# A change to a kernel

A Trainium2 kernel in Tile. Each change is traced through the code before it is run; then its result is given, and at the end why.

## The inputs

From the reference program:

~~~python
D_MODEL = 1024
BATCH = 1
SEQ = 256
DEPTH = 1
PLE_DIM = 256
MIX_WIDTH = D_MODEL
GDN_WIDTH = MIX_WIDTH // 2
HGRN_WIDTH = MIX_WIDTH - GDN_WIDTH
HEAD_DIM = 128
GDN_HEADS = GDN_WIDTH // HEAD_DIM
HGRN_HEADS = HGRN_WIDTH // HEAD_DIM
CONV_WIDTH = 4
GDN_CHUNK = 64
HGRN_CHUNK = 16
D_FF = 4 * D_MODEL
EPS = 1e-6
OFF_GDN_QKV = 0
OFF_GDN_Z = OFF_GDN_QKV + 3 * GDN_WIDTH
OFF_GDN_A = OFF_GDN_Z + GDN_WIDTH
OFF_GDN_B = OFF_GDN_A + GDN_HEADS
OFF_HG_F = OFF_GDN_B + GDN_HEADS
OFF_HG_I = OFF_HG_F + HGRN_WIDTH
OFF_HG_Q = OFF_HG_I + HGRN_WIDTH
OFF_HG_G = OFF_HG_Q + HGRN_WIDTH
IN_COLS = OFF_HG_G + HGRN_WIDTH
N_META = 16
D_MIX = D_MODEL
D_SC = D_MIX // 2
D_CF = D_MIX - D_SC
N_GROUPS_SC = 8
N_GROUPS_CF = 8
SC_WIDTH = 3
CF_WIDTH = 31
D_IN = 3 * D_SC + 2 * D_CF
PEER_HEADS = 8
PEER_N_KEYS = 128
PEER_N_EXPERTS = PEER_N_KEYS * PEER_N_KEYS
PEER_D_KEY = 256
PEER_D_HALF = PEER_D_KEY // 2
PEER_TOPK = 16
PEER_CHUNK = 256
_drawn_inputs = setup_inputs
def setup_inputs(seed=0):
    out = dict(first_inputs(seed))
    for name, value in second_inputs(seed + 1).items():
        if name != "x":
            out[name + "_2"] = value
    return out
def setup_inputs(seed=0):
    import zlib
    import numpy as np
    out = dict(_drawn_inputs(seed))
    spreads = {}
    factors = {'gdn_a_log': 3.465,
     'gdn_dt_bias': 7.044,
     'gdn_norm': 3.982,
     'hgrn_norm': 3.323,
     'post_mix_norm': 2.894,
     'pre_mlp_norm': 3.158,
     'post_mlp_norm': 9.367,
     'ple_norm': 17.365,
     'norm_mix_g_2': 3.244,
     'cf_conv_b_2': 10.276,
     'cf_ln_g_2': 26.144,
     'cf_ln_b_2': 25.012,
     'out_norm_g_sc_2': 29.18,
     'out_norm_g_cf_2': 25.795,
     'norm_ffn_g_2': 19.804,
     'final_norm_g_2': 8.018}
    for name, (base, spread) in spreads.items():
        noise = np.random.default_rng([zlib.crc32(name.encode()), seed]).standard_normal(out[name].shape)
        drawn = base * np.exp(spread * noise) if base else spread * noise
        out[name] = __import__('jax').numpy.asarray(drawn.astype(out[name].dtype))
    for name, factor in factors.items():
        out[name] = (out[name] * factor).astype(out[name].dtype)
    return out
~~~

## The kernel

This version passes the check below. Parts that the changes do not touch are left out, as marked.

~~~python
from contextlib import ExitStack
import concourse.bass as bass
import concourse.tile as tile
from concourse import mybir
from concourse._compat import with_exitstack
import concourse._compat as _compat
def _warn_once_fixed(msg, *args, **kwargs):
    pass
_compat.warn_once_per_call_stack = _warn_once_fixed
_compat.log.warn_once_per_call_stack = _warn_once_fixed
FT = mybir.dt.float32
BF = mybir.dt.bfloat16
# ... lines 13 to 15 left out
OP = mybir.AluOpType
AX = mybir.AxisListType
P = 128
T = 256
D = 1024
KT = D // P
EPS = 1e-6
NEG = -3.0e38
N_META = 16
TM = T + N_META
DBG = None
@with_exitstack
def body(ctx: ExitStack, tc: tile.TileContext, A, out):
    nc = tc.nc
    V, S, G, PE = nc.vector, nc.scalar, nc.gpsimd, nc.tensor
    def dbg(name, t, view=lambda o: o):
        if DBG is not None and name in DBG:
            nc.sync.dma_start(view(DBG[name]), t)
# ... lines 34 to 44 stand in the diff
    for c in range(2):
# ... lines 46 to 57 stand in the diff
    upper = consts.tile([P, P], FT, name="upper")
# ... lines 59 to 65 left out
    gnorm = consts.tile([P, P], FT, name="gnorm")
    hnorm = consts.tile([P, P], FT, name="hnorm")
    at = {}
    with ExitStack() as st:
        tp_ = st.enter_context(pool("init"))
        ji = tp_.tile([P, P], I32, name="ji")
        G.iota(ji, pattern=[[1, P]], base=0, channel_multiplier=-1)
        V.tensor_scalar(ident, ji, 0.0, None, op0=OP.is_equal)
        rowsrc = [("pre_mix_norm", 8), ("pre_mlp_norm", 8), ("norm_mix_g_2", 8), ("norm_ffn_g_2", 8),
# ... lines 75 to 80 left out
        for name, n in rowsrc:
            a = A[name]
            nc.scalar.dma_start(rows[0][r:r + n, :], bass.AP(tensor=a.tensor, offset=a.offset, ap=[[P, n], [1, P]]))
            at[name] = (0, r)
            r += n
        a = A["cf_conv_w_2"]
        nc.scalar.dma_start(rows[1][:124, :], bass.AP(tensor=a.tensor, offset=a.offset, ap=[[P, 124], [1, P]]))
        at["cf_conv_w_2"] = (1, 0)
        nc.scalar.dma_start(adt[:, 0:4], bc(A["gdn_a_log"], 4))
        nc.scalar.dma_start(adt[:, 4:8], bc(A["gdn_dt_bias"], 4))
# ... lines 91 to 97 stand in the diff
        V.tensor_scalar(negm, upper, 1.0, 1.0e30, op0=OP.subtract, op1=OP.mult)
        strict = tp_.tile([P, P], FT, name="strict")
        V.tensor_scalar(strict, ji, 0.0, None, op0=OP.is_gt)
        ii = tp_.tile([P, P], I32, name="ii")
        jj = tp_.tile([P, P], I32, name="jj")
        G.iota(ii, pattern=[[1, P]], base=0, channel_multiplier=0)
        G.iota(jj, pattern=[[0, P]], base=0, channel_multiplier=1)
        xj = tp_.tile([P, P], I32, name="xj")
        V.tensor_tensor(xj, ii, jj, op=OP.bitwise_xor)
        xf = tp_.tile([P, P], FT, name="xf")
        V.tensor_tensor(xf, xj, strict, op=OP.mult)
# ... lines 109 to 114 left out
        G.iota(iota16, pattern=[[1, 16]], base=0, channel_multiplier=0, allow_small_or_imprecise_dtypes=True)
    def col(name, i, n=1):
        b, r0 = at[name]
# ... lines 118 to 144 stand in the diff
            if g is None:
                S.copy(d, pt[:, :m, :np_])
# ... lines 147 to 182 stand in the diff
    uhalo = carry.tile([P, 4, 30], FT, name="uhalo")
    xhalo = carry.tile([P, 4, 2], FT, name="xhalo")
    ea = carry.tile([P, 4], FT, name="ea")
    lb = carry.tile([P, 4], FT, name="lb")
# ... lines 187 to 196 stand in the diff
            def conv(blk, ps):
# ... lines 198 to 202 left out
                S.copy(q[:, 3:], ps)
# ... lines 204 to 206 left out
                V.tensor_scalar(y, q[:, 0:P], col("gdn_conv", blk), None, op0=OP.mult)
                for k in range(1, 4):
                    V.scalar_tensor_tensor(y, q[:, k:k + P], col("gdn_conv", k * 12 + blk), y,
# ... lines 210 to 222 stand in the diff
                    S.activation(z[:, :260], ps[:, :260], AF.Silu)
                else:
# ... lines 225 to 241 stand in the diff
        S.activation(beta, a["ab"][:, 4:8], AF.Sigmoid)
# ... lines 243 to 246 left out
        S.activation(u, u, AF.Exp, scale=-1.0)
        S.activation(u, u, AF.Ln, bias=1.0)
        V.scalar_tensor_tensor(u, t, 0.0, u, op0=OP.max, op1=OP.add)
        gdec = mp.tile([P, 4], FT, name="gdec")
# ... lines 251 to 267 stand in the diff
            else:
                xn = mp.tile([P, 4, P], FT, name="vb")
                V.tensor_tensor(xn, pt, head4(beta), op=OP.mult)
            nat.append(xn)
# ... lines 272 to 288 stand in the diff
        S.copy(gs, gcR)
        kbT = m2.tile([P, 4, P], FT, name="kbT", tag="t4")
        V.tensor_tensor(kbT, bR, knT, op=OP.mult)
        gd = m2.tile([P, 4, P], FT, name="gd", tag="t4")
        V.tensor_tensor(gd, gs, over4(ident), op=OP.mult)
        gc = mp.tile([P, 4], FT, name="gc")
        V.tensor_reduce(gc, gd, axis=AX.X, op=OP.add)
        dt = mp.tile([P, 4, P], FT, name="dt")
# ... lines 297 to 308 stand in the diff
        V.tensor_tensor(qkd, qk, dt, op=OP.mult)
        X = m2.tile([P, 4, P], FT, name="X", tag="X")
# ... lines 311 to 317 stand in the diff
        S.copy(Tm, pt)
# ... lines 319 to 350 stand in the diff
            kt = mp.tile([P, 4], FT, name="kt")
# ... lines 352 to 358 stand in the diff
        else:
            eg = mp.tile([P, 4], FT, name="eg")
# ... lines 361 to 372 stand in the diff
            S.copy(vn, pu)
# ... lines 374 to 386 stand in the diff
            V.tensor_sub(lb, lgt, lgt)
# ... lines 388 to 392 left out
            V.tensor_scalar(olb, lb, -1.0, 1.0, op0=OP.mult, op1=OP.add)
        kT = mp.tile([P, 4, P], FT, name="kT")
# ... lines 395 to 401 stand in the diff
        S.activation(X_, X_, AF.Exp, scale=-1.0)
        S.activation(X_, X_, AF.Ln, bias=1.0)
        V.scalar_tensor_tensor(ca, fT, 0.0, X_, op0=OP.min, op1=OP.subtract)
        K_ = fT
        V.tensor_scalar(K_, fT, -1.0, 80.0, op0=OP.mult, op1=OP.min)
        S.activation(K_, K_, AF.Exp)
        V.tensor_tensor(K_, K_, head4(lb), op=OP.mult)
        S.activation(X_, K_, AF.Ln, bias=1.0)
# ... lines 410 to 416 stand in the diff
        for l in range(7):
# ... lines 418 to 422 left out
            cL, cR = halves(cc)
            xL, xR = halves(X_)
            S.activation(xL, cL, AF.Exp)
# ... lines 426 to 455 stand in the diff
                PE.matmul(po[:, b, :], Q_[:, b, :], S1h[:, b, :], start=False, stop=True)
        V.tensor_copy(o, po)
# ... lines 458 to 539 stand in the diff
        with ExitStack() as mx:
            mp = mx.enter_context(pool("cv"))
            m2 = mx.enter_context(pool("cv2", 2))
            x2 = mp.tile([P, KT, W], FT, name="x2")
# ... lines 544 to 551 stand in the diff
                V.memset(uc[:, :, :14], 0.0)
# ... lines 553 to 559 stand in the diff
                V.tensor_scalar(cf[:, b, :], uc[:, b, 0:P], col("cf_conv_w_2", b), col("cf_conv_b_2", b),
                                op0=OP.mult, op1=OP.add)
# ... lines 562 to 571 stand in the diff
                else:
# ... lines 573 to 579 stand in the diff
            sc = mp.tile([P, 4, P], FT, name="sc")
            def conv3(b, ps):
                V.tensor_scalar(sc[:, b, :], xv[:, b, 0:P], col("sc_conv_w_2", b), None, op0=OP.mult)
                for k in range(1, 3):
# ... lines 584 to 592 stand in the diff
                V.tensor_scalar(o, ps[:, :P], scale, bias, op0=OP.mult, op1=OP.add)
                return o
            def part_rstd(src):
                sq = mp.tile([P, 4, P], FT, name="sqc")
                V.tensor_mul(sq, src, src)
                ms = part_sum(sq, 1.0 / 512, EPS)
                S.activation(ms, ms, AF.Sqrt)
# ... lines 600 to 606 stand in the diff
            V.tensor_tensor(cf, cf, over4(rs), op=OP.mult)
            for b in range(4):
                S.activation(cf[:, b, :], cf[:, b, :], AF.Silu, scale=col("cf_ln_g_2", b), bias=col("cf_ln_b_2", b))
            for i, (src, gn) in enumerate(((sc, "out_norm_g_sc_2"), (cf, "out_norm_g_cf_2"))):
                rs = part_rstd(src)
                V.tensor_tensor(src, src, over4(rs), op=OP.mult)
# ... lines 613 to 651 stand in the diff
                S.copy(sc, ps[:, :2 * P].rearrange("p (s n) -> p s n", s=2))
# ... lines 653 to 663 left out
                V.tensor_tensor(cand, v16[:, 0, :][:, :, None].to_broadcast([P, 16, 16]),
                                v16[:, 1, :][:, None, :].to_broadcast([P, 16, 16]), op=OP.add)
# ... lines 666 to 675 left out
                for s in range(2):
# ... lines 677 to 690 left out
                    V.tensor_reduce(es, eq, axis=AX.X, op=OP.add)
# ... lines 692 to 755 stand in the diff
        "cf_conv_w_2", "cf_conv_b_2", "cf_ln_g_2", "cf_ln_b_2", "out_norm_g_sc_2", "out_norm_g_cf_2", "w_out_2",
        "norm_ffn_g_2", "peer_w_q_2", "peer_sub_keys_2", "peer_u_2", "peer_v_2", "final_norm_g_2"]
def kernel(**inputs):
# ... lines 759 to 763 left out
    for name in _INS:
        a = np.ascontiguousarray(inputs[name])
        arrays[f"in_{name}_dram"] = a
        args[name] = nc.dram_tensor(f"in_{name}_dram", a.shape, mybir.dt.from_np(a.dtype), kind="ExternalInput").ap()
    out = nc.dram_tensor("out_0_dram", (1, T, D), FT, kind="ExternalOutput").ap()
# ... lines 769 to 772 left out
~~~

## The check

Each version is built for the chip and then run in the instruction-level simulator with its race detector on. The run must end, and the outputs must be finite and agree with the reference within bounds. A version can fail by a data race, a semaphore race, a deadlock, NaN or inf, wrong values, a read of memory that it has not written, or a refusal by the build. The simulator fills memory that was never written with NaN and refuses most reads of bytes that still belong to an earlier tile. Tile gives a tile its slot at its first write; tiles of one tag take their slots in the order in which the code first writes them, while other ready work may be reordered; a deadlock over slots is found when the kernel is built.

## Change 1, to the kernel above

~~~diff
--- before.py
+++ after.py
@@ -34,11 +34,19 @@
     def pool(name, bufs=1, side="left"):
         return tc.tile_pool(name=name, bufs=bufs, side=side, reuse_waits="tile")
     consts = ctx.enter_context(pool("consts"))
-    small = ctx.enter_context(pool("small", 2))
     resid = ctx.enter_context(pool("resid"))
-    pmm = ctx.enter_context(tc.tile_pool(name="pmm", bufs=4, space=bass.MemoryType.PSUM))
-    ptp = ctx.enter_context(tc.tile_pool(name="ptp", bufs=2, space=bass.MemoryType.PSUM))
-    pva = ctx.enter_context(tc.tile_pool(name="pva", bufs=1, space=bass.MemoryType.PSUM))
+    def psum(name, bufs, cx=ctx):
+        return cx.enter_context(tc.tile_pool(name=name, bufs=bufs, space=bass.MemoryType.PSUM))
+    class Stream:
+        def __init__(self, name, pmm, ptp=None, small=None, scratch=None, ring=None, xp=None):
+            self.pmm, self.ptp, self.small, self.scratch, self.ring, self.xp = pmm, ptp, small, scratch, ring, xp
+            self.name = name
+        def mm(self, shape=(P, 512)):
+            return self.pmm.tile(list(shape), FT, name="mm" + self.name, tag="mm")
+        def tp(self):
+            if self.ptp is None:
+                return self.mm((P, 4, P))
+            return self.ptp.tile([P, 4, P], FT, name="tp" + self.name, tag="tp")
     def bc(ap, n):
         return bass.AP(tensor=ap.tensor, offset=ap.offset, ap=[[0, P], [1, n]])
     h = []
@@ -46,12 +54,14 @@
         t = resid.tile([P, D], FT, name=f"h{c}")
         nc.sync.dma_start(t, A["x"][0, c * P:(c + 1) * P, :])
         h.append(t)
-    w2p = ctx.enter_context(pool("w2", 4, "right"))
+    w2p = ctx.enter_context(pool("w2", 3, "right"))
     w1ctx = ctx.enter_context(ExitStack())
-    w1p = w1ctx.enter_context(pool("w1", 5, "right"))
-    wring = [w1p, w2p]
-    def load_w(c, w, c0, n, kt=KT, k0=0):
-        t = wring[c].tile([P, kt, n], FT, name="w", tag="w")
+    w1p = w1ctx.enter_context(pool("w1", 3, "right"))
+    p0mm, p0tp, p1mm = psum("p0mm", 2), psum("p0tp", 1), psum("p1mm", 2)
+    mixps = ctx.enter_context(ExitStack())
+    pg, ph = psum("pg", 2, mixps), psum("ph", 1, mixps)
+    def load_w(Z, w, c0, n, kt=KT, k0=0):
+        t = Z.ring.tile([P, kt, n], FT, name="w", tag="w")
         nc.sync.dma_start(t, w.rearrange("(k p) n -> p k n", p=P)[:, k0:k0 + kt, c0:c0 + n])
         return t
     ident = consts.tile([P, P], FT, name="ident")
@@ -91,7 +101,7 @@
         nc.scalar.dma_start(gnorm, bc(A["gdn_norm"], P))
         nc.scalar.dma_start(hnorm, bc(A["hgrn_norm"], P))
         for i in range(2):
-            pt = ptp.tile([P, P], FT, name="ptc", tag="tp")
+            pt = p0tp.tile([P, 4, P], FT, name="ptc", tag="tp")[:, 0, :]
             PE.transpose(pt, rows[i], ident)
             V.tensor_copy(cols[i], pt)
         V.tensor_scalar(upper, ji, 0.0, None, op0=OP.is_ge)
@@ -118,27 +128,39 @@
         return cols[b][:, r0 + i:r0 + i + n]
     pr = ctx.enter_context(pool("peer"))
     carry = ctx.enter_context(pool("carry"))
-    xpool = ctx.enter_context(pool("xT", 2))
-    aout = ctx.enter_context(pool("aout", 2))
+    st = []
+    for c in range(2):
+        st.append(Stream(str(c), (p0mm, p1mm)[c], (p0tp, None)[c],
+                         small=ctx.enter_context(pool(f"small{c}", 2)),
+                         scratch=ctx.enter_context(pool(f"scratch{c}", 2 - c)),
+                         ring=(w1p, w2p)[c], xp=ctx.enter_context(pool(f"xT{c}", 2 - c))))
+    ain = ctx.enter_context(pool("ain", 2))
+    aout1 = ctx.enter_context(pool("aout1"))
+    mixctx = ctx.enter_context(ExitStack())
+    Zg = Stream("g", pg, small=mixctx.enter_context(pool("smallg", 2)))
+    Zh = Stream("h", ph, small=mixctx.enter_context(pool("smallh", 2)))
+    mixp, mix2 = mixctx.enter_context(pool("mp")), mixctx.enter_context(pool("m2", 2))
+    a0ctx = ctx.enter_context(ExitStack())
+    aouts = [a0ctx.enter_context(pool("aout0")), aout1]
     def gain(pl, name, tag, n=D):
-        t = pl.tile([P, n], FT, name=tag)
+        t = pl.tile([P, n], FT, name="gain", tag=tag)
         nc.sync.dma_start(t, bc(A[name], n))
         return t
-    def rsqrt_of(ss, n, scale, np_=P):
-        t = small.tile([P, n], FT, name="rs", tag=f"rs{n}")
+    def rsqrt_of(Z, ss, n, scale, np_=P):
+        t = Z.small.tile([P, n], FT, name="rs", tag=f"rs{n}")
         G.tensor_scalar(t[:np_], ss[:np_], scale, EPS, op0=OP.mult, op1=OP.add)
-        r_ = small.tile([P, n], FT, name="rr", tag=f"rr{n}")
+        r_ = Z.small.tile([P, n], FT, name="rr", tag=f"rr{n}")
         G.tensor_tensor(r_[:np_], t[:np_], mhalf[:np_, :n], op=OP.pow)
         return r_
-    def row_rstd(x, pl, n=D, np_=P):
-        jk = pl.tile([P, n], FT, name="jk", tag="jk", bufs=1)
-        ss = small.tile([P, 1], FT, name="ss", tag="ss")
+    def row_rstd(Z, x, n=D, np_=P):
+        jk = Z.scratch.tile([P, n], FT, name="jk", tag="jk")
+        ss = Z.small.tile([P, 1], FT, name="ss", tag="ss")
         S.activation(jk[:np_], x, AF.Square, accum_out=ss[:np_])
-        return rsqrt_of(ss, 1, 1.0 / n, np_)
-    def transpose_in(dst, x, n, g=None, np_=P, c0=0):
+        return rsqrt_of(Z, ss, 1, 1.0 / n, np_)
+    def transpose_in(Z, dst, x, n, g=None, np_=P, c0=0):
         for k0 in range(0, n, 4):
             m = min(4, n - k0)
-            pt = ptp.tile([P, 4, P], FT, name="pt", tag="tp")
+            pt = Z.tp()
             for k in range(m):
                 PE.transpose(pt[:, k, :np_], x[:np_, (k0 + k) * P:(k0 + k + 1) * P], ident[:np_, :np_])
             d = dst[:, k0:k0 + m, c0:c0 + np_]
@@ -147,36 +169,34 @@
             else:
                 V.tensor_tensor(d, pt[:, :m, :np_],
                                 g[:, k0:k0 + m][:, :, None].to_broadcast([P, m, np_]), op=OP.mult)
-    def norm_T(dst, x, pl, gname, np_=P, c0=0):
-        r_ = row_rstd(x[:np_], pl, np_=np_)
-        xs = pl.tile([P, D], FT, name="xs", tag="jk", bufs=1)
+    def norm_T(Z, dst, x, gname, np_=P, c0=0):
+        r_ = row_rstd(Z, x[:np_], np_=np_)
+        xs = Z.scratch.tile([P, D], FT, name="xs", tag="jk")
         V.tensor_scalar(xs[:np_], x[:np_], r_[:np_], None, op0=OP.mult)
-        transpose_in(dst, xs, KT, g=col(gname, 0, 8), np_=np_, c0=c0)
-    def nat512(c, xT, w, c0):
-        ps = pmm.tile([P, 512], FT, name="ps", tag="mm")
+        transpose_in(Z, dst, xs, KT, g=col(gname, 0, 8), np_=np_, c0=c0)
+    def nat512(Z, xT, w, c0):
+        ps = Z.mm()
         for kh in range(2):
-            wt = load_w(c, w, c0, 512, kt=4, k0=kh * 4)
+            wt = load_w(Z, w, c0, 512, kt=4, k0=kh * 4)
             for k in range(4):
                 PE.matmul(ps, xT[:, kh * 4 + k, :], wt[:, k, :], start=kh + k == 0, stop=kh * 4 + k == 7)
         return ps
-    def trans_blocks(c, xT, w, c0, nb, n, evac):
+    def trans_blocks(Z, xT, w, c0, nb, n, evac):
         for b0 in range(0, nb, 2):
-            wt = load_w(c, w, c0 + b0 * P, 2 * P)
+            wt = load_w(Z, w, c0 + b0 * P, 2 * P)
             for b in range(2):
-                ps = pmm.tile([P, 512], FT, name="ps", tag="mm")
+                ps = Z.mm()
                 for k in range(KT):
                     PE.matmul(ps[:, :n], wt[:, k, b * P:(b + 1) * P], xT[:, k, :n], start=k == 0, stop=k == KT - 1)
                 evac(b0 + b, ps[:, :n])
-    def post_norm_add(y, c, pl, gt):
-        r_ = row_rstd(y, pl)
+    def post_norm_add(Z, y, c, gt):
+        r_ = row_rstd(Z, y)
         V.scalar_tensor_tensor(y, y, r_, gt, op0=OP.mult, op1=OP.mult)
         V.tensor_add(h[c], h[c], y)
     def head4(ap):
         return ap[:, :, None].to_broadcast([P, 4, P])
     def over4(ap):
         return ap[:, None, :].to_broadcast([P, 4, P])
-    def psum4(name):
-        return pmm.tile([P, 4, P], FT, name=name, tag="mm")
     S1 = carry.tile([P, 4, P], FT, name="S1")
     S1h = carry.tile([P, 4, P], FT, name="S1h")
     halo = carry.tile([P, 12, 3], FT, name="halo")
@@ -187,10 +207,11 @@
     olb = carry.tile([P, 4], FT, name="olb")
     def stage_in(c):
         o = {}
-        with ExitStack() as mx:
-            m2 = mx.enter_context(pool("ain", 2))
-            xT = xpool.tile([P, KT, P], FT, name="xT", tag="xT")
-            norm_T(xT, h[c], m2, "pre_mix_norm")
+        Z = st[c]
+        if True:
+            m2, aout = ain, aouts[c]
+            xT = Z.xp.tile([P, KT, P], FT, name="xT", tag="xT")
+            norm_T(Z, xT, h[c], "pre_mix_norm")
             w_in = A["w_in"][0]
             cv = aout.tile([P, 3, 4, P], FT, name="cv")
             cur = {}
@@ -210,13 +231,13 @@
                                            op0=OP.mult, op1=OP.add)
                 if blk % 4 == 3:
                     S.activation(cv[:, blk // 4], cv[:, blk // 4], AF.Silu)
-            trans_blocks(c, xT, w_in, 0, 12, P, conv)
+            trans_blocks(Z, xT, w_in, 0, 12, P, conv)
             o["cv"] = cv
             z = aout.tile([P, 512], FT, name="z")
             ab = aout.tile([P, 8], FT, name="ab")
             for i in (1, 0):
-                wt = load_w(c, w_in, 1536 + 260 * i, 260)
-                ps = pmm.tile([P, 512], FT, name="ps", tag="mm")
+                wt = load_w(Z, w_in, 1536 + 260 * i, 260)
+                ps = Z.mm()
                 for k in range(KT):
                     PE.matmul(ps[:, :260], xT[:, k, :], wt[:, k, :], start=k == 0, stop=k == KT - 1)
                 if i == 0:
@@ -225,17 +246,18 @@
                     V.tensor_copy(ab, ps[:, 252:260])
                     S.activation(z[:, 260:], ps[:, :252], AF.Silu)
             fT = aout.tile([P, 4, P], FT, name="fT")
-            trans_blocks(c, xT, w_in, 2056, 4, P, lambda b, ps: V.tensor_copy(fT[:, b, :], ps))
+            trans_blocks(Z, xT, w_in, 2056, 4, P, lambda b, ps: V.tensor_copy(fT[:, b, :], ps))
             qT = aout.tile([P, 4, P], FT, name="qT")
-            trans_blocks(c, xT, w_in, 3080, 4, P, lambda b, ps: S.activation(qT[:, b, :], ps, AF.Silu))
+            trans_blocks(Z, xT, w_in, 3080, 4, P, lambda b, ps: S.activation(qT[:, b, :], ps, AF.Silu))
             iN = aout.tile([P, 512], FT, name="iN")
-            V.tensor_copy(iN, nat512(c, xT, w_in, 2568))
+            V.tensor_copy(iN, nat512(Z, xT, w_in, 2568))
             gN = aout.tile([P, 512], FT, name="gN")
-            S.activation(gN, nat512(c, xT, w_in, 3592), AF.Silu)
+            S.activation(gN, nat512(Z, xT, w_in, 3592), AF.Silu)
             o.update(z=z, ab=ab, fT=fT, qT=qT, iN=iN, gN=gN)
         return o
     def gdn(c, a, mp, m2):
         cv = a["cv"]
+        Z = Zg
         if c == 0:
             S.activation(ea, adt[:, 0:4], AF.Exp)
         beta = mp.tile([P, 4], FT, name="beta")
@@ -251,17 +273,17 @@
         V.scalar_tensor_tensor(gdec, u, -1.0, ea, op0=OP.mult, op1=OP.mult)
         nat = []
         for s in range(3):
-            pt = ptp.tile([P, 4, P], FT, name="pt", tag="tp")
+            pt = Z.tp()
             for b in range(4):
                 PE.transpose(pt[:, b, :], cv[:, s, b, :], ident)
             if s < 2:
-                xn = mp.tile([P, 4, P], FT, name=f"nat{s}")
+                xn = mp.tile([P, 4, P], FT, name=f"nat{s}", tag=f"nat{s}")
                 S.copy(xn, pt)
                 sq = m2.tile([P, 4, P], FT, name="sq", tag="t4")
                 V.tensor_mul(sq, xn, xn)
-                ss = small.tile([P, 4], FT, name="ss4")
+                ss = Z.small.tile([P, 4], FT, name="ss4")
                 V.tensor_reduce(ss, sq, axis=AX.X, op=OP.add)
-                rr = rsqrt_of(ss, 4, 1.0)
+                rr = rsqrt_of(Z, ss, 4, 1.0)
                 if s == 0:
                     V.tensor_scalar(rr, rr, float(P) ** -0.5, None, op0=OP.mult)
                 V.tensor_tensor(xn, xn, head4(rr), op=OP.mult)
@@ -272,17 +294,17 @@
         qn, kn, vb = nat
         qkT = []
         for s in range(2):
-            pt = ptp.tile([P, 4, P], FT, name="pt", tag="tp")
+            pt = Z.tp()
             for b in range(4):
                 PE.transpose(pt[:, b, :], nat[s][:, b, :], ident)
             xt_ = mp.tile([P, 4, P], FT, name=f"qk{s}T")
             S.copy(xt_, pt)
             qkT.append(xt_)
         qnT, knT = qkT
-        gcR = psum4("gcR")
+        gcR = Z.mm((P, 4, P))
         for b in range(4):
             PE.matmul(gcR[:, b, :], gdec[:, b:b + 1].to_broadcast([P, P]), upper, start=True, stop=True)
-        bR = psum4("bR")
+        bR = Z.mm((P, 4, P))
         for b in range(4):
             PE.matmul(bR[:, b, :], beta[:, b:b + 1].to_broadcast([P, P]), ident, start=True, stop=True)
         gs = mp.tile([P, 4, P], FT, name="gs")
@@ -297,12 +319,12 @@
         for b in range(4):
             V.scalar_tensor_tensor(dt[:, b, :], gs[:, b, :], gc[:, b:b + 1], negm, op0=OP.subtract, op1=OP.min)
         S.activation(dt, dt, AF.Exp)
-        kb = psum4("kb")
+        kb = Z.mm((P, 4, P))
         for b in range(4):
             PE.matmul(kb[:, b, :], knT[:, b, :], kbT[:, b, :], start=True, stop=True)
         NT = mp.tile([P, 4, P], FT, name="NT")
         V.tensor_tensor(NT, kb, dt, op=OP.mult)
-        qk = psum4("qk")
+        qk = Z.mm((P, 4, P))
         for b in range(4):
             PE.matmul(qk[:, b, :], knT[:, b, :], qnT[:, b, :], start=True, stop=True)
         qkd = mp.tile([P, 4, P], FT, name="qkd")
@@ -311,7 +333,7 @@
         nm = m2.tile([P, 4, P], FT, name="nm", tag="nm")
         V.tensor_tensor(nm, NT, over4(lev[:, 0, :]), op=OP.mult)
         V.tensor_tensor(X, over4(ident), nm, op=OP.subtract)
-        pt = ptp.tile([P, 4, P], FT, name="pt", tag="tp")
+        pt = Z.tp()
         for b in range(4):
             PE.transpose(pt[:, b, :], X[:, b, :], ident)
         Tm = m2.tile([P, 4, P], FT, name="Tm", tag="Tm")
@@ -319,32 +341,32 @@
         for l in range(1, 7):
             nm = m2.tile([P, 4, P], FT, name="nm", tag="nm")
             V.tensor_tensor(nm, NT, over4(lev[:, l, :]), op=OP.mult)
-            py = psum4("py")
+            py = Z.mm((P, 4, P))
             for b in range(4):
                 PE.matmul(py[:, b, :], nm[:, b, :], Tm[:, b, :], start=True, stop=True)
             y = mp.tile([P, 4, P], FT, name="y", tag="y")
             S.copy(y, py)
-            pz = psum4("pz")
+            pz = Z.mm((P, 4, P))
             for b in range(4):
                 PE.matmul(pz[:, b, :], y[:, b, :], X[:, b, :], start=True, stop=True)
             X2 = m2.tile([P, 4, P], FT, name="X", tag="X")
             V.tensor_tensor(X2, X, pz, op=OP.subtract)
             if l < 6:
-                pz2 = psum4("pz")
+                pz2 = Z.mm((P, 4, P))
                 for b in range(4):
                     PE.matmul(pz2[:, b, :], X[:, b, :], y[:, b, :], start=True, stop=True)
                 T2 = m2.tile([P, 4, P], FT, name="Tm", tag="Tm")
                 V.tensor_tensor(T2, Tm, pz2, op=OP.subtract)
                 Tm = T2
             X = X2
-        o = mp.tile([P, 4, P], FT, name="oa")
+        o = mp.tile([P, 4, P], FT, name="oa", tag="nat0")
         vn = mp.tile([P, 4, P], FT, name="vn", tag="y")
         if c == 0:
-            pu = psum4("pu")
+            pu = Z.mm((P, 4, P))
             for b in range(4):
                 PE.matmul(pu[:, b, :], X[:, b, :], vb[:, b, :], start=True, stop=True)
             S.copy(vn, pu)
-            po = psum4("po")
+            po = Z.mm((P, 4, P))
             for b in range(4):
                 PE.matmul(po[:, b, :], qkd[:, b, :], vn[:, b, :], start=True, stop=True)
             V.tensor_copy(o, po)
@@ -352,7 +374,7 @@
             V.tensor_tensor(kt, gs[:, :, P - 1], gc, op=OP.subtract)
             S.activation(kt, kt, AF.Exp)
             V.tensor_tensor(kn, kn, head4(kt), op=OP.mult)
-            p1 = psum4("p1")
+            p1 = Z.mm((P, 4, P))
             for b in range(4):
                 PE.matmul(p1[:, b, :], kn[:, b, :], vn[:, b, :], start=True, stop=True)
             S.copy(S1, p1)
@@ -361,12 +383,12 @@
             S.activation(eg, gc, AF.Exp)
             V.tensor_mul(eg, eg, beta)
             V.tensor_tensor(kn, kn, head4(eg), op=OP.mult)
-            pw = psum4("pw")
+            pw = Z.mm((P, 4, P))
             for b in range(4):
                 PE.matmul(pw[:, b, :], kn[:, b, :], X[:, b, :], start=True, stop=True)
             wT = m2.tile([P, 4, P], FT, name="wT", tag="Tm")
             V.tensor_scalar(wT, pw, -1.0, None, op0=OP.mult)
-            pu = psum4("pu")
+            pu = Z.mm((P, 4, P))
             for b in range(4):
                 PE.matmul(pu[:, b, :], X[:, b, :], vb[:, b, :], start=True, stop=False)
                 PE.matmul(pu[:, b, :], wT[:, b, :], S1[:, b, :], start=False, stop=True)
@@ -374,13 +396,14 @@
             S.activation(gs, gs, AF.Exp)
             qg = m2.tile([P, 4, P], FT, name="qg", tag="t4")
             V.tensor_tensor(qg, qnT, gs, op=OP.mult)
-            po = psum4("po")
+            po = Z.mm((P, 4, P))
             for b in range(4):
                 PE.matmul(po[:, b, :], qg[:, b, :], S1[:, b, :], start=True, stop=False)
                 PE.matmul(po[:, b, :], qkd[:, b, :], vn[:, b, :], start=False, stop=True)
             V.tensor_copy(o, po)
         return o
     def hgrn(c, a, mp, m2):
+        Z = Zh
         fT, qT, iN = a["fT"], a["qT"], a["iN"]
         if c == 0:
             lgt = col("hgrn_lb_logits", 0, 4)
@@ -395,7 +418,7 @@
         S.activation(kT, fT, AF.Sigmoid, scale=-1.0)
         V.tensor_tensor(kT, kT, head4(olb), op=OP.mult)
         ca = mp.tile([P, 4, P], FT, name="ca")
-        cc = mp.tile([P, 4, P], FT, name="cc")
+        cc = mp.tile([P, 4, P], FT, name="cc", tag="cc")
         X_ = mp.tile([P, 4, P], FT, name="Xh")
         Q_ = mp.tile([P, 4, P], FT, name="Qh")
         S.activation(X_, fT, AF.Abs)
@@ -410,7 +433,7 @@
         V.tensor_add(ca, ca, X_)
         V.memset(cc, 0.0)
         att = mp.tile([P, 4, P], FT, name="att")
-        pa = psum4("pa")
+        pa = Z.mm((P, 4, P))
         for b in range(4):
             PE.matmul(pa[:, b, :], kT[:, b, :], qT[:, b, :], start=True, stop=True)
         V.tensor_tensor(att, pa, over4(ident), op=OP.mult)
@@ -426,30 +449,30 @@
             S.activation(xR, aR, AF.Exp)
             V.tensor_mul(Q_, qT, X_)
             V.tensor_mul(K_, kT, X_)
-            pa = psum4("pa")
+            pa = Z.mm((P, 4, P))
             for b in range(4):
                 PE.matmul(pa[:, b, :], K_[:, b, :], Q_[:, b, :], start=True, stop=True)
             V.copy_predicated(att, over4(lev[:, l, :]).bitcast(U32), pa)
             n = 4 * P // (2 * s)
             V.tensor_tensor(cL, cL, aR[:, :, s - 1:s].to_broadcast([P, n, s]), op=OP.add)
             V.tensor_tensor(aR, aR, aL[:, :, s - 1:s].to_broadcast([P, n, s]), op=OP.add)
-        o = mp.tile([P, 4, P], FT, name="ob")
+        o = mp.tile([P, 4, P], FT, name="ob", tag="cc")
         if c == 0:
             S.activation(X_, cc, AF.Exp)
             V.tensor_mul(K_, kT, X_)
-            pt = ptp.tile([P, 4, P], FT, name="pt", tag="tp")
+            pt = Z.tp()
             for b in range(4):
                 PE.transpose(pt[:, b, :], K_[:, b, :], ident)
             ksn = mp.tile([P, 4, P], FT, name="ksn", tag="Xh")
             S.copy(ksn, pt)
-            p1 = psum4("p1")
+            p1 = Z.mm((P, 4, P))
             for b in range(4):
                 PE.matmul(p1[:, b, :], ksn[:, b, :], iN[:, b * P:(b + 1) * P], start=True, stop=True)
             S.copy(S1h, p1)
         else:
             S.activation(X_, ca, AF.Exp)
             V.tensor_mul(Q_, qT, X_)
-        po = psum4("po")
+        po = Z.mm((P, 4, P))
         for b in range(4):
             PE.matmul(po[:, b, :], att[:, b, :], iN[:, b * P:(b + 1) * P], start=True, stop=c == 0)
             if c == 1:
@@ -458,82 +481,81 @@
         return o
     def stage_mix(c, a):
         rows_ = slice(c * P, (c + 1) * P)
-        with ExitStack() as mx:
-            mp = mx.enter_context(pool("mp"))
-            m2 = mx.enter_context(pool("m2", 2))
-            oa = gdn(c, a, mp, m2)
-            ob = hgrn(c, a, mp, m2)
-            dbg("oa_raw", oa, lambda o: o[rows_].rearrange("p (h d) -> p h d", h=4))
-            dbg("ob_raw", ob, lambda o: o[rows_].rearrange("p (h d) -> p h d", h=4))
-            mixT = xpool.tile([P, KT, P], FT, name="mixT", tag="xT")
-            for i, (o, gt, wn) in enumerate(((oa, a["z"], gnorm), (ob, a["gN"], hnorm))):
-                sq = m2.tile([P, 4, P], FT, name="sq", tag="t4")
-                V.tensor_mul(sq, o, o)
-                ss = small.tile([P, 4], FT, name="ss4")
-                V.tensor_reduce(ss, sq, axis=AX.X, op=OP.add)
-                rr = rsqrt_of(ss, 4, 1.0 / P)
-                V.tensor_tensor(o, o, head4(rr), op=OP.mult)
-                V.tensor_tensor(o, o, over4(wn), op=OP.mult)
-                V.tensor_tensor(o, o, gt.rearrange("p (h d) -> p h d", h=4), op=OP.mult)
-                dbg("mix", o, lambda q: q[rows_, i * 512:(i + 1) * 512].rearrange("p (h d) -> p h d", h=4))
-                transpose_in(mixT[:, i * 4:(i + 1) * 4, :], o.rearrange("p h d -> p (h d)"), 4)
+        mixT = st[c].xp.tile([P, KT, P], FT, name="mixT", tag="xT")
+        for i in range(2):
+            o = (gdn, hgrn)[i](c, a, mixp, mix2)
+            Z, gt, wn = ((Zg, a["z"], gnorm), (Zh, a["gN"], hnorm))[i]
+            dbg(("oa_raw", "ob_raw")[i], o, lambda o: o[rows_].rearrange("p (h d) -> p h d", h=4))
+            sq = mix2.tile([P, 4, P], FT, name="sq", tag=("t4", "t4h")[i], bufs=2 - i)
+            V.tensor_mul(sq, o, o)
+            ss = Z.small.tile([P, 4], FT, name="ss4")
+            V.tensor_reduce(ss, sq, axis=AX.X, op=OP.add)
+            rr = rsqrt_of(Z, ss, 4, 1.0 / P)
+            V.tensor_tensor(o, o, head4(rr), op=OP.mult)
+            V.tensor_tensor(o, o, over4(wn), op=OP.mult)
+            V.tensor_tensor(o, o, gt.rearrange("p (h d) -> p h d", h=4), op=OP.mult)
+            dbg("mix", o, lambda q: q[rows_, i * 512:(i + 1) * 512].rearrange("p (h d) -> p h d", h=4))
+            transpose_in(Z, mixT[:, i * 4:(i + 1) * 4, :], o.rearrange("p h d -> p (h d)"), 4)
         return mixT
     def stage_mlp(c, mixT):
+        Z = st[c]
         rows_ = slice(c * P, (c + 1) * P)
         with ExitStack() as mx:
             mp = mx.enter_context(pool("mlp"))
             m2 = mx.enter_context(pool("mlp2", 2))
-            gt = gain(m2, "post_mix_norm", "gb")
-            gt2 = gain(m2, "post_mlp_norm", "gb")
-            y = mp.tile([P, D], FT, name="y")
+            m1 = mp
+            gt = gain(m1, "post_mix_norm", "gb")
+            y = mp.tile([P, D], FT, name="y", tag="y")
             for n in range(2):
-                S.copy(y[:, n * 512:(n + 1) * 512], nat512(c, mixT, A["w_out"][0], n * 512))
-            post_norm_add(y, c, mp, gt)
+                S.copy(y[:, n * 512:(n + 1) * 512], nat512(Z, mixT, A["w_out"][0], n * 512))
+            post_norm_add(Z, y, c, gt)
             dbg("h1", h[c], lambda o: o[rows_])
-            xT = xpool.tile([P, KT, P], FT, name="xT", tag="xT")
-            norm_T(xT, h[c], mp, "pre_mlp_norm")
+            xT = Z.xp.tile([P, KT, P], FT, name="xT", tag="xT")
+            norm_T(Z, xT, h[c], "pre_mlp_norm")
             uT = mp.tile([P, 32, P], FT, name="uT")
             def relu2(b, ps):
                 r_ = m2.tile([P, P], FT, name="relu")
                 S.activation(r_, ps, AF.Relu)
                 V.tensor_mul(uT[:, b, :], r_, r_)
-            trans_blocks(c, xT, A["w_mlp_up"][0], 0, 32, P, relu2)
-            acc = [pmm.tile([P, 512], FT, name="dn", tag="mm") for i in range(2)]
+            trans_blocks(Z, xT, A["w_mlp_up"][0], 0, 32, P, relu2)
+            acc = [Z.mm() for i in range(2)]
             for kc in range(16):
-                wt = load_w(c, A["w_mlp_down"][0], 0, D, kt=2, k0=kc * 2)
+                wt = load_w(Z, A["w_mlp_down"][0], 0, D, kt=2, k0=kc * 2)
                 for k in range(2):
                     kk = kc * 2 + k
                     for n in range(2):
                         PE.matmul(acc[n], uT[:, kk, :], wt[:, k, n * 512:(n + 1) * 512], start=kk == 0, stop=kk == 31)
-            y = mp.tile([P, D], FT, name="y")
+            y = mp.tile([P, D], FT, name="y", tag="y")
             for n in range(2):
                 S.copy(y[:, n * 512:(n + 1) * 512], acc[n])
-            post_norm_add(y, c, mp, gt2)
+            gt = gain(m1, "post_mlp_norm", "gb")
+            post_norm_add(Z, y, c, gt)
             dbg("h2", h[c], lambda o: o[rows_])
-            gt = gain(m2, "ple_norm", "gb")
+            gt = gain(m1, "ple_norm", "gb")
             pn = mp.tile([P, 2 * P], FT, name="pn")
             nc.sync.dma_start(pn, A["p"][0, 0, rows_, :])
             pT = mp.tile([P, 2, P], FT, name="pT")
-            transpose_in(pT, pn, 2)
-            wt = load_w(c, A["w_ple_proj"][0], 0, D, kt=2)
-            e = mp.tile([P, D], FT, name="e")
+            transpose_in(Z, pT, pn, 2)
+            wt = load_w(Z, A["w_ple_proj"][0], 0, D, kt=2)
+            e = mp.tile([P, D], FT, name="e", tag="y")
             for n in range(2):
-                ps = pmm.tile([P, 512], FT, name="ps", tag="mm")
+                ps = Z.mm()
                 for k in range(2):
                     PE.matmul(ps, pT[:, k, :], wt[:, k, n * 512:(n + 1) * 512], start=k == 0, stop=k == 1)
                 S.copy(e[:, n * 512:(n + 1) * 512], ps)
-            r_ = row_rstd(e, mp)
+            r_ = row_rstd(Z, e)
             V.scalar_tensor_tensor(e, e, r_, gt, op0=OP.mult, op1=OP.mult)
-            xT = xpool.tile([P, KT, P], FT, name="xT", tag="xT")
-            transpose_in(xT, h[c], KT)
+            xT = Z.xp.tile([P, KT, P], FT, name="xT", tag="xT")
+            transpose_in(Z, xT, h[c], KT)
             for n in range(2):
                 ns = slice(n * 512, (n + 1) * 512)
-                sg = m2.tile([P, 512], FT, name="sg")
-                S.activation(sg, nat512(c, xT, A["w_ple_gate"][0], n * 512), AF.Sigmoid)
+                sg = m1.tile([P, 512], FT, name="sg")
+                S.activation(sg, nat512(Z, xT, A["w_ple_gate"][0], n * 512), AF.Sigmoid)
                 V.tensor_mul(sg, sg, e[:, ns])
                 V.tensor_add(h[c][:, ns], h[c][:, ns], sg)
             dbg("h3", h[c], lambda o: o[rows_])
     def stage_conv(c):
+        Z = st[c]
         rows_ = slice(c * P, (c + 1) * P)
         M = N_META if c == 0 else 0
         W = P + M
@@ -544,8 +566,8 @@
             if c == 0:
                 mt = mp.tile([P, D], FT, name="mt")
                 nc.sync.dma_start(mt[:N_META], A["meta_tokens_2"])
-                norm_T(x2, mt, mp, "norm_mix_g_2", np_=N_META, c0=0)
-            norm_T(x2, h[c], mp, "norm_mix_g_2", c0=M)
+                norm_T(Z, x2, mt, "norm_mix_g_2", np_=N_META, c0=0)
+            norm_T(Z, x2, h[c], "norm_mix_g_2", c0=M)
             w2 = A["w_in_2"][0]
             uc = mp.tile([P, 4, 30 + P], FT, name="uc")
             if c == 0:
@@ -553,7 +575,7 @@
             else:
                 V.tensor_copy(uc[:, :, :30], uhalo)
             sg = mp.tile([P, 4, W], FT, name="sgg")
-            trans_blocks(c, x2, w2, 2048, 4, W, lambda b, ps: S.activation(sg[:, b, :], ps, AF.Sigmoid))
+            trans_blocks(Z, x2, w2, 2048, 4, W, lambda b, ps: S.activation(sg[:, b, :], ps, AF.Sigmoid))
             cf = mp.tile([P, 4, P], FT, name="cf")
             def conv31(b, ps):
                 V.tensor_tensor(uc[:, b, 30 - M:], ps, sg[:, b, :], op=OP.mult)
@@ -562,10 +584,10 @@
                 for k in range(1, 31):
                     V.scalar_tensor_tensor(cf[:, b, :], uc[:, b, k:k + P], col("cf_conv_w_2", k * 4 + b), cf[:, b, :],
                                            op0=OP.mult, op1=OP.add)
-            trans_blocks(c, x2, w2, 1536, 4, W, conv31)
+            trans_blocks(Z, x2, w2, 1536, 4, W, conv31)
             xv = mp.tile([P, 4, 2 + P], FT, name="xv")
             xm = mp.tile([P, 4, W], FT, name="xm")
-            trans_blocks(c, x2, w2, 0, 4, W, lambda b, ps: S.copy(xm[:, b, :], ps))
+            trans_blocks(Z, x2, w2, 0, 4, W, lambda b, ps: S.copy(xm[:, b, :], ps))
             def cxv(b, ps):
                 if c == 0:
                     V.tensor_tensor(xv[:, b, :], ps[:, M - 2:], xm[:, b, M - 2:], op=OP.mult)
@@ -573,7 +595,7 @@
                     V.tensor_tensor(xv[:, b, 2:], ps, xm[:, b, :], op=OP.mult)
             if c == 1:
                 V.tensor_copy(xv[:, :, 0:2], xhalo)
-            trans_blocks(c, x2, w2, 1024, 4, W, cxv)
+            trans_blocks(Z, x2, w2, 1024, 4, W, cxv)
             if c == 0:
                 V.tensor_copy(uhalo, uc[:, :, P:])
                 V.tensor_copy(xhalo, xv[:, :, P:])
@@ -584,9 +606,9 @@
                     V.scalar_tensor_tensor(sc[:, b, :], xv[:, b, k:k + P], col("sc_conv_w_2", k * 4 + b),
                                            sc[:, b, :], op0=OP.mult, op1=OP.add)
                 V.tensor_tensor(sc[:, b, :], ps, sc[:, b, :], op=OP.mult)
-            trans_blocks(c, x2[:, :, M:], w2, 512, 4, P, conv3)
+            trans_blocks(Z, x2[:, :, M:], w2, 512, 4, P, conv3)
             def part_sum(src, scale, bias):
-                ps = pmm.tile([P, 512], FT, name="psm", tag="mm")
+                ps = Z.mm()
                 for b in range(4):
                     PE.matmul(ps[:, :P], ones, src[:, b, :], start=b == 0, stop=b == 3)
                 o = m2.tile([P, P], FT, name="psm_")
@@ -600,7 +622,7 @@
                 o = m2.tile([P, P], FT, name="rstdc")
                 V.reciprocal(o, ms)
                 return o
-            y2 = xpool.tile([P, KT, P], FT, name="y2", tag="xT")
+            y2 = Z.xp.tile([P, KT, P], FT, name="y2", tag="xT")
             mu = part_sum(cf, 1.0 / 512, 0.0)
             V.tensor_tensor(cf, cf, over4(mu), op=OP.subtract)
             rs = part_rstd(cf)
@@ -613,39 +635,48 @@
                 V.tensor_tensor(y2[:, i * 4:(i + 1) * 4, :], src, head4(col(gn, 0, 4)), op=OP.mult)
             for n in range(2):
                 ns = slice(n * 512, (n + 1) * 512)
-                V.tensor_tensor(h[c][:, ns], nat512(c, y2, A["w_out_2"][0], n * 512), h[c][:, ns], op=OP.add)
+                V.tensor_tensor(h[c][:, ns], nat512(Z, y2, A["w_out_2"][0], n * 512), h[c][:, ns], op=OP.add)
             dbg("h4", h[c], lambda o: o[rows_])
     hn = [pr.tile([P, D], FT, name=f"hn{c}") for c in range(2)]
     idx = [pr.tile([P, P], I32, name=f"idx{c}") for c in range(2)]
     gates = [pr.tile([P, 8, 16], FT, name=f"gates{c}") for c in range(2)]
     act = [pr.tile([P, P], FT, name=f"act{c}") for c in range(2)]
     skT = []
-    def keys(mp):
-        sk = mp.tile([P, 16, P], FT, name="sk")
-        nc.sync.dma_start(sk, A["peer_sub_keys_2"][0].rearrange("h s n d -> n (h s) d"))
+    def keys(Z, mp):
         t = mp.tile([P, 16, P], FT, name="skT")
-        for g in range(4):
-            pt = ptp.tile([P, 4, P], FT, name="pt", tag="tp")
-            for k in range(4):
-                PE.transpose(pt[:, k, :], sk[:, g * 4 + k, :], ident)
-            S.copy(t[:, g * 4:(g + 1) * 4, :], pt)
+        src = A["peer_sub_keys_2"][0].rearrange("h s n d -> n (h s) d")
+        for i in range(2):
+            sk = Z.scratch.tile([P, 8, P], FT, name="sk", tag="jk")
+            nc.sync.dma_start(sk, src[:, i * 8:(i + 1) * 8, :])
+            for g in range(2):
+                pt = Z.tp()
+                for k in range(4):
+                    PE.transpose(pt[:, k, :], sk[:, g * 4 + k, :], ident)
+                S.copy(t[:, i * 8 + g * 4:i * 8 + (g + 1) * 4, :], pt)
         return t
-    def stage_route(c):
+    key_t = []
+    def stage_hn(c, mp):
         rows_ = slice(c * P, (c + 1) * P)
-        with ExitStack() as mx:
-            mp = mx.enter_context(pool("rt"))
-            m2 = mx.enter_context(pool("rt2", 2))
-            gt = gain(mp, "norm_ffn_g_2", "gffn")
-            skT = keys(mp)
-            r_ = row_rstd(h[c], mp)
+        if True:
+            Z = st[c]
+            Z.ring = w2p
+            gt = gain(Z.scratch, "norm_ffn_g_2", "jk")
+            if not key_t:
+                key_t.append(keys(Z, mp))
+            skT = key_t[0]
+            r_ = row_rstd(Z, h[c])
             V.scalar_tensor_tensor(hn[c], h[c], r_, gt, op0=OP.mult, op1=OP.mult)
-            xT = xpool.tile([P, KT, P], FT, name="xT", tag="xT")
-            transpose_in(xT, hn[c], KT)
+            xT = Z.xp.tile([P, KT, P], FT, name="xT", tag="xT")
+            transpose_in(Z, xT, hn[c], KT)
             dbg("hn4", hn[c], lambda o: o[rows_])
-            for hd in range(8):
+        return xT, skT
+    def route(c, hd, xT, skT, m2):
+        Z = st[c]
+        if True:
+            if True:
                 qh = m2.tile([P, 2, P], FT, name="qh")
-                trans_blocks(c, xT, A["peer_w_q_2"][0], hd * 256, 2, P, lambda b, ps: S.copy(qh[:, b, :], ps))
-                ps = pmm.tile([P, 512], FT, name="pss", tag="mm")
+                trans_blocks(Z, xT, A["peer_w_q_2"][0], hd * 256, 2, P, lambda b, ps: S.copy(qh[:, b, :], ps))
+                ps = Z.mm()
                 sc = m2.tile([P, 2, P], FT, name="scores")
                 for s in range(2):
                     PE.matmul(ps[:, s * P:(s + 1) * P], qh[:, s, :], skT[:, hd * 2 + s, :], start=True, stop=True)
@@ -692,64 +723,70 @@
                     sel.append(es)
                 V.scalar_tensor_tensor(idx[c][:, hd * 16:(hd + 1) * 16], sel[0], 128.0, sel[1],
                                        op0=OP.mult, op1=OP.add)
-            dbg("idx", idx[c], lambda o: o[rows_])
-            dbg("gates", gates[c], lambda o: o[rows_].rearrange("p (h k) -> p h k", h=8))
-    def stage_experts(c, gb, wk):
+    def experts(c, hd, acc, gb, wk):
+        hs = slice(hd * 16, hd * 16 + 16)
+        for s in range(hd * 16, hd * 16 + 16):
+            rw = gb.tile([P, D], FT, name="rw")
+            G.indirect_dma_start(out=rw, out_offset=None, in_=A["peer_u_2"][0],
+                                 in_offset=bass.IndirectOffsetOnAxis(ap=idx[c][:, s:s + 1], axis=0))
+            V.tensor_tensor_reduce(rw, rw, hn[c], 1.0, 0.0, OP.mult, OP.add, accum_out=act[c][:, s:s + 1])
+        wg = wk.tile([P, 16], FT, name="wg", bufs=2)
+        S.activation(wg, act[c][:, hs], AF.Gelu_apprx_tanh)
+        V.tensor_mul(wg, wg, gates[c][:, hd, :])
+        for k in range(16):
+            s = hd * 16 + k
+            rw = gb.tile([P, D], FT, name="rw")
+            G.indirect_dma_start(out=rw, out_offset=None, in_=A["peer_v_2"][0],
+                                 in_offset=bass.IndirectOffsetOnAxis(ap=idx[c][:, s:s + 1], axis=0))
+            if VDVE(c, k):
+                V.scalar_tensor_tensor(h[c], rw, wg[:, k:k + 1], h[c], op0=OP.mult, op1=OP.add)
+            else:
+                dg = wk.tile([P, P], FT, name="dg", bufs=3)
+                S.activation(dg, ident, AF.Copy, scale=wg[:, k:k + 1])
+                first = hd == 0 and not any(not VDVE(c, j) for j in range(k))
+                last = hd == 7 and not any(not VDVE(c, j) for j in range(k + 1, 16))
+                for n in range(2):
+                    PE.matmul(acc[:, n * 512:(n + 1) * 512], dg, rw[:, n * 512:(n + 1) * 512], start=first, stop=last)
+    def stage_peer(c, mp, m2, gb, wk):
+        rows_ = slice(c * P, (c + 1) * P)
+        xT, skT = stage_hn(c, mp)
         acc = pva.tile([P, D], FT, name="vacc")
         for hd in range(8):
-            hs = slice(hd * 16, hd * 16 + 16)
-            for s in range(hd * 16, hd * 16 + 16):
-                rw = gb.tile([P, D], FT, name="rw")
-                G.indirect_dma_start(out=rw, out_offset=None, in_=A["peer_u_2"][0],
-                                     in_offset=bass.IndirectOffsetOnAxis(ap=idx[c][:, s:s + 1], axis=0))
-                V.tensor_tensor_reduce(rw, rw, hn[c], 1.0, 0.0, OP.mult, OP.add, accum_out=act[c][:, s:s + 1])
-            wg = wk.tile([P, 16], FT, name="wg")
-            S.activation(wg, act[c][:, hs], AF.Gelu_apprx_tanh)
-            V.tensor_mul(wg, wg, gates[c][:, hd, :])
-            for k in range(16):
-                s = hd * 16 + k
-                rw = gb.tile([P, D], FT, name="rw")
-                G.indirect_dma_start(out=rw, out_offset=None, in_=A["peer_v_2"][0],
-                                     in_offset=bass.IndirectOffsetOnAxis(ap=idx[c][:, s:s + 1], axis=0))
-                if VDVE(c, k):
-                    V.scalar_tensor_tensor(h[c], rw, wg[:, k:k + 1], h[c], op0=OP.mult, op1=OP.add)
-                else:
-                    dg = wk.tile([P, P], FT, name="dg", bufs=3)
-                    S.activation(dg, ident, AF.Copy, scale=wg[:, k:k + 1])
-                    first, last = hd == 0 and k == VFIRST(c), hd == 7 and k == VLAST(c)
-                    for n in range(2):
-                        PE.matmul(acc[:, n * 512:(n + 1) * 512], dg, rw[:, n * 512:(n + 1) * 512], start=first, stop=last)
+            route(c, hd, xT, skT, m2)
+            experts(c, hd, acc, gb, wk)
+        dbg("idx", idx[c], lambda o: o[rows_])
+        dbg("gates", gates[c], lambda o: o[rows_].rearrange("p (h k) -> p h k", h=8))
         for n in range(2):
             ns = slice(n * 512, (n + 1) * 512)
             V.tensor_tensor(h[c][:, ns], acc[:, ns], h[c][:, ns], op=OP.add)
-        dbg("h5", h[c], lambda o: o[c * P:(c + 1) * P])
-        gfin = gain(wk, "final_norm_g_2", "gfin")
-        r_ = row_rstd(h[c], wk)
+        dbg("h5", h[c], lambda o: o[rows_])
+        gfin = gain(st[c].scratch, "final_norm_g_2", "jk")
+        r_ = row_rstd(st[c], h[c])
         V.scalar_tensor_tensor(h[c], h[c], r_, gfin, op0=OP.mult, op1=OP.mult)
-        nc.sync.dma_start(out[0, c * P:(c + 1) * P, :], h[c])
-    a0 = stage_in(0)
-    mixT = stage_mix(0, a0)
+        nc.sync.dma_start(out[0, rows_, :], h[c])
+    with tc.high_priority(offset=100000):
+        a0 = stage_in(0)
+        mixT0 = stage_mix(0, a0)
+    a0ctx.close()
     a1 = stage_in(1)
+    mixT1 = stage_mix(1, a1)
+    mixps.close()
     with tc.high_priority(offset=100000):
-        stage_mlp(0, mixT)
+        stage_mlp(0, mixT0)
         stage_conv(0)
-        stage_route(0)
-    w1ctx.close()
-    gb = ctx.enter_context(pool("gb", 7, "right"))
-    wk = ctx.enter_context(pool("wk", 1, "right"))
-    with tc.high_priority(offset=50000):
-        stage_experts(0, gb, wk)
-    mixT = stage_mix(1, a1)
-    stage_mlp(1, mixT)
+        w1ctx.close()
+        rt = ctx.enter_context(pool("rt", 1, "right"))
+        rt2 = ctx.enter_context(pool("rt2", 2, "right"))
+        gb = ctx.enter_context(pool("gb", 6, "right"))
+        wk = ctx.enter_context(pool("wk", 1, "right"))
+        pva = psum("pva", 1)
+        stage_peer(0, rt, rt2, gb, wk)
+    mixctx.close()
+    stage_mlp(1, mixT1)
     stage_conv(1)
-    stage_route(1)
-    stage_experts(1, gb, wk)
+    stage_peer(1, rt, rt2, gb, wk)
 def VDVE(c, k):
-    return k % 4 == 3
-def VFIRST(c):
-    return 0
-def VLAST(c):
-    return 14
+    return k % 2 == 1
 _INS = ["x", "p", "pre_mix_norm", "w_in", "gdn_conv", "gdn_a_log", "gdn_dt_bias", "gdn_norm", "hgrn_lb_logits",
         "hgrn_norm", "w_out", "post_mix_norm", "pre_mlp_norm", "w_mlp_up", "w_mlp_down", "post_mlp_norm",
         "w_ple_proj", "ple_norm", "w_ple_gate", "meta_tokens_2", "norm_mix_g_2", "w_in_2", "sc_conv_w_2",
~~~

### Trace

1. Hunks in order.
 - Pools: `small` goes. `Stream` arrives with `mm()` and `tp()`. Rings become `w2` 3 and `w1` 3. PSUM pools are `p0mm` 2, `p0tp` 1, `p1mm` 2, `pg` 2, `ph` 1.
 - Init: the transpose target is a slice of a `p0tp` tile.
 - Per stream pools: `small{c}` 2, `scratch{c}` `2 - c`, `xT{c}` `2 - c`; then `ain`, `aout1`, the mix pools and `aout0`.
 - Helpers: `gain`, `rsqrt_of`, `row_rstd`, `norm_T`, `nat512`, `trans_blocks` take `Z`. Tags "jk" move to `Z.scratch`.
 - `stage_in`, `gdn`, `hgrn`, `stage_mix`: streams, with `oa` on tag "nat0" and `ob` on tag "cc".
 - `stage_mlp`: "gb" has one buffer, and `e` shares tag "y".
 - `stage_conv`: `Z` only.
 - `keys`, `stage_hn`, `route`, `experts`, `stage_peer`: gains and `sk` sit on scratch tag "jk".
 - Driver: new order, priorities and pool closes. `VDVE` becomes `k % 2 == 1`.

2. PSUM count. First phase: 2+1+2+2+1 = 8 banks, and the Trainium skill's PSUM page gives 8 banks of 2 KiB per partition. `mixps.close()` returns 3. `pva` holds [128, 1024] fp32, 4 KiB, so 2 banks: 5+2 = 7. It fits.

3. Pool nesting. Left side: `mixctx` pools, then `aout0`; `a0ctx.close()` pops the top. `mlp` and `cv` pools open and close above `m2`. `mixctx.close()` then finds its pools on top. Right side: `w2`, then `w1`; `w1ctx.close()` pops `w1` before `rt` opens. `stage_conv(0)` is the last user of `w1p`, since `stage_hn` runs `Z.ring = w2p` before `route` loads weights. Order holds.

4. Slots in `gdn` with `pg` of 2, where `tp()` also draws from tag "mm". `gcR` takes one slot and `bR` the other. `S.copy(gs, gcR)` and the `kbT` multiply empty them before `kb` is written. At l = 1: `py` is read into `y`, then `pz`, read by `X2`, then `pz2`, read by `T2`. Each reader depends only on earlier tiles. The same goes for l = 3, and l = 6 has no `pz2`. No cycle.

5. `ph` has one slot. In `hgrn`, `pa` is written, read by the `att` multiply, and then written anew at l = 0; `copy_predicated` reads it before l = 1. At l = 6 likewise. Then come `pt` (copied to `ksn`), `p1` (copied to `S1h`) and `po` (copied to `o`). One live tile at a time suffices.

6. Retagged outputs. Could `oa` on "nat0" overwrite `qn` too soon? `qn` is last read by the transposes making `qk0T`, before any write to `o`. `ob` shares "cc": for c = 0, `S.activation(X_, cc, AF.Exp)` reads `cc` after the tile() call, but the slot is only given at the first write of `o`, `V.tensor_copy(o, po)`. For c = 0 that write depends on `att` and `iN`, and the release of `cc` waits for all its readers, none of which needs `o`. Closed.

7. `stage_mlp`, one "gb" slot: `post_mix_norm` is consumed by the first `post_norm_add`; the second gain is written after it and consumed; `ple_norm` follows. "y" goes first `y`, second `y`, then `e`, each consumed before the next. `acc` takes both `mm` slots of the stream, with no other `mm` write between their first matmul and the `S.copy` pair. `row_rstd` uses scratch "jk", and no gain lives in scratch here. For c = 1, `norm_T` writes `jk`, whose only accessor is the Square activation; then `xs` takes the single slot. No hold.

8. `xT1` has one slot: `xT` of `stage_in(1)` is dead before `mixT1`; `mixT1` is read only by the `w_out` products before the next `xT`; then the gate `xT`, `y2` and the `stage_hn` `xT` follow in sequence. Fine.

9. Space in the MLP phase, the tightest. Left: consts about 8,300 (partly unprinted), resid 8,192, peer 11,264, carry about 4,800, scratch 12,288, xT 12,288, smalls and `ain` about 1,900, `aout1` 16,416, `mp` about 33,100, `m2` 18,432: about 126,980. `mlp` adds 29,696. Right: 6 × 8,320 = 49,920. The total is near 206,596 against about 208 KiB. The terms for `consts` and `ain` include unprinted lines, so it cannot be settled exactly, but nothing printed exceeds the limit.

10. Accumulation in `acc` with the new `VDVE`: k = 0 at hd = 0 gives `first` True, k = 2 False. At hd = 7, k = 14 leaves only j = 15, which is VDVE, so `last` is True; k = 12 is not last. Each of the two halves fills one bank. Flags are correct.

11. Scratch tag "jk" in `stage_hn(0)`, `scratch0` with 2 slots. `gt` takes slot A and lives until the `hn` multiply. `sk` i = 0 takes slot B, its transposes release it, `sk` i = 1 takes B again, then `jk` of `row_rstd` takes B. `hn` is then formed and A is freed. At the end `gfin` and `jk` take the two slots. Works.

12. The same lines for c = 1. `small=..., scratch=ctx.enter_context(pool(f"scratch{c}", 2 - c))` gives 2 - 1 = 1 slot. `gt = gain(Z.scratch, "norm_ffn_g_2", "jk")` writes `gt` by `dma_start` and holds that slot. `key_t` is filled, so `keys` is skipped. Next `r_ = row_rstd(Z, h[c])` makes `jk = Z.scratch.tile([P, n], FT, name="jk", tag="jk")`, same pool and same tag, and `S.activation(jk[:np_], x, AF.Square, accum_out=ss[:np_])` is its first write.

13. Can `gt` be released before that write? Its only reader is `V.scalar_tensor_tensor(hn[c], h[c], r_, gt, ...)`. That needs `r_`, which comes from `rsqrt_of` on `ss`, which the Square activation produces. The activation needs the slot `gt` holds. Could the scheduler write `jk` first and `gt` after? Tiles of one tag are first written in code order, and `gain` precedes `row_rstd`. `gain` passes no `bufs`, and no line widens the tag. The cycle is closed: activation waits on `gt`'s release, release waits on the multiply, multiply waits on the activation.

14. The end of `stage_peer(1)` repeats it: `gfin` in `st[1].scratch` tag "jk", then `row_rstd(st[1], h[1])`, then the multiply reading `gfin`. The first occurrence, in `stage_hn(1)`, is met earlier.

15. Weighing: the slot cycle in `stage_hn(1)` holds on every schedule and is found while the kernel is built, before any simulated value exists. The space sum is the only rival, and it appears to fit. The forecast is a deadlock over the single `scratch1` slot of tag "jk".

Verdict before the run: it deadlocks (chance of passing: 4 in 100).

### Result

The version deadlocked.

~~~text
DeadlockException: Deadlock detected!
Tile jk_6395 (needed by I-6397, InstActivation from kernel.py::158) is waiting for a slot of tag 'jk' (without tag= or offset=, a tile's tag is its name) of pool 'scratch1' (bufs=1); all of that tag's slots are held by gain_6393.
Tile w_7210 (needed by I-7211, InstDMACopy from kernel.py::65) is waiting for a slot of tag 'w' (without tag= or offset=, a tile's tag is its name) of pool 'w2' (bufs=3); all of that tag's slots are held by w_6418, w_6682, w_6946.
If the tiles on a line above must be live at the same time, raise bufs= for their tag or give some of them another tag.
  line 806, in kernel: with tile.TileContext(nc) as tc:
~~~

## Trying a fix

Step 13 found this: `jk_6395` (I-6397) waits for the one `scratch1` slot, held by `gain_6393`. `w_7210` (I-7211) follows from it: the `w2` holders likely await products needing `hn[1]`. A repair can form the statistic before the gain; step 14's place too, without adding SBUF.

~~~diff
--- before.py
+++ after.py
@@ -661,9 +661,9 @@
             Z = st[c]
             Z.ring = w2p
-            gt = gain(Z.scratch, "norm_ffn_g_2", "jk")
             if not key_t:
                 key_t.append(keys(Z, mp))
             skT = key_t[0]
             r_ = row_rstd(Z, h[c])
+            gt = gain(Z.scratch, "norm_ffn_g_2", "jk")
             V.scalar_tensor_tensor(hn[c], h[c], r_, gt, op0=OP.mult, op1=OP.mult)
             xT = Z.xp.tile([P, KT, P], FT, name="xT", tag="xT")
@@ -761,6 +761,6 @@
             V.tensor_tensor(h[c][:, ns], acc[:, ns], h[c][:, ns], op=OP.add)
         dbg("h5", h[c], lambda o: o[rows_])
+        r_ = row_rstd(st[c], h[c])
         gfin = gain(st[c].scratch, "final_norm_g_2", "jk")
-        r_ = row_rstd(st[c], h[c])
         V.scalar_tensor_tensor(h[c], h[c], r_, gfin, op0=OP.mult, op1=OP.mult)
         nc.sync.dma_start(out[0, rows_, :], h[c])
~~~

In both places `jk` is now written first and its only accessor is the Square activation, so the slot frees without waiting for the gain; the multiply then frees the gain. With `hn[1]` formed, the `w2` slots turn over. Nothing grows, so the space total stays as traced. The remaining risk is a second fault that the deadlock hid, such as a race or a wrong value, since no simulated value has been seen yet. Chance of passing: 84 in 100.

The patched version passed the check.

The run confirms that writing `jk` before the gain, in `stage_hn` and at the end of `stage_peer`, cures the deadlock without another slot; the `w2` wait went with it. The layout fits and the hidden fault that the forecast allowed for did not appear. The two hunks were tested only together, and the patched version was not run on a chip. In these two places of stream 1 the gain's load now waits for the `Square` activation that holds the one slot.

## Why change 1 failed

The deciding rule is in the check section: a slot is given at first write, and tiles of one tag are first written in code order. A tile that is written earlier and released only through the result of a later one must therefore not share a single slot with it. Before the change separate tags protected both places: the gains had "gffn" and "gfin", while `row_rstd` used "jk".

On a chip. The build stops while the instructions are being ordered, so no program exists and nothing reaches a chip.

The trace in hindsight. One detail of step 1 is false: `gain` does not take `Z`; it is still `def gain(pl, name, tag, n=D)`, and the caller passes the pool, as in `gain(Z.scratch, ...)`. Nothing later in the trace rests on it. Steps 12 and 13 hold and decided the case. Step 14's second cycle, with `gfin`, was never reported on its own; the patched version removes it by the same reordering. Step 9 rested on left-out lines for `consts` and `ain`, and called the MLP phase "the tightest" although the tiles of `rt2` are only partly printed. Its printed terms recount to 206,596. The patch adds no pool or tile, so the passing run settles that the layout fits.

To carry over. When a scratch tag is shared by a loaded constant and a helper's temporary, and the buffer count varies by stream (`2 - c`), count the tiles live at once for the smallest count: a constant read only after the helper's result needs a slot other than the temporary's, or has to be loaded after the helper's temporary.
